# A change to a kernel

A Trainium2 kernel in raw Bass. Each change is traced through the code before it is run; then its result is given, and at the end why.

## The inputs

From the reference program:

~~~python
D_MODEL = 1024
BATCH = 1
SEQ = 512
DEPTH = 1
D_MIX = D_MODEL
N_GROUPS = 4
GROUP = D_MIX // N_GROUPS
HEAD_DIM = 64
LRU_BLOCKS = GROUP // HEAD_DIM
LRU_BLOCK_DIM = GROUP // LRU_BLOCKS
LRU_CONV = 4
LRU_C = 8.0
SC_CONV = 3
FOX_HEADS = GROUP // HEAD_DIM
NSA_HEADS = GROUP // HEAD_DIM
CMP_LEN = 32
CMP_STRIDE = 16
CMP_HIDDEN = 128
SLC_BLOCK = 64
SLC_TOPK = 16
WINDOW = 512
Q_BLOCK = 128
REL_BUCKETS = 32
REL_MAX_DIST = 128
D_FF = ((8 * D_MODEL // 3 + 255) // 256) * 256
NEG_INF = -1e30
BIG = 1e30
RMS_EPS = 1e-6
C_LRU_X = 0
C_LRU_G = C_LRU_X + GROUP
C_SC_B = C_LRU_G + GROUP
C_SC_C = C_SC_B + GROUP
C_SC_X = C_SC_C + GROUP
C_FOX_Q = C_SC_X + GROUP
C_FOX_K = C_FOX_Q + GROUP
C_FOX_V = C_FOX_K + GROUP
C_FOX_F = C_FOX_V + GROUP
C_NSA_Q = C_FOX_F + FOX_HEADS
C_NSA_KV = C_NSA_Q + GROUP
C_NSA_G = C_NSA_KV + 6 * HEAD_DIM
N_IN = C_NSA_G + 3 * NSA_HEADS
DEPTH_2 = 4
N_MIXERS = 3
GRID_W = 64
EPS = 1e-6
CONV_WIDTH = 31
NAT_HEADS = 16
NAT_MAX_KH = 8
NAT_KW = 16
def setup_inputs(seed=0):
    out = dict(first_inputs(seed))
    for name, value in second_inputs(seed + 1).items():
        if name != "x":
            out[name + "_2"] = value
    return out
def setup_inputs(seed=0):
    import zlib
    import numpy as np
    out = dict(_drawn_inputs(seed))
    spreads = {}
    factors = {'lru_b_gates': 8.0,
     'fox_f_bias': 27.944,
     'fox_qk_norm': 4.907,
     'nsa_qk_norm': 5.835,
     'nsa_gate_bias': 8.0,
     'norm_ffn': 3.622,
     'norm1_g_2': 2.846,
     'conv_b_in_2': 3.824,
     'conv_ln_g_2': 3.867,
     'conv_ln_b_2': 3.996,
     'nat_q_norm_g_2': 8.0,
     'nat_k_norm_g_2': 8.0,
     'nat_rpb_2': 50.414,
     'ret_gn_g_2': 26.617,
     'norm2_g_2': 5.169,
     'conv_dw_b_2': 3.264,
     'ffn_dw_b_2': 5.319}
    for name, (base, spread) in spreads.items():
        noise = np.random.default_rng([zlib.crc32(name.encode()), seed]).standard_normal(out[name].shape)
        drawn = base * np.exp(spread * noise) if base else spread * noise
        out[name] = __import__('jax').numpy.asarray(drawn.astype(out[name].dtype))
    for name, factor in factors.items():
        out[name] = (out[name] * factor).astype(out[name].dtype)
    return out
~~~

## The kernel

This version passes the check below. Parts that the changes do not touch are left out, as marked.

~~~python
import itertools
import math
from collections import deque
from contextlib import ExitStack
import numpy as np
import concourse.bass as bass
from concourse import mybir
T = 512
D = 1024
DC = 8
FFC = 22
EPS = 1e-6
# ... lines 13 to 15 left out
NRAW = 4
NSPLIT = 3
# ... lines 18 to 36 left out
    out, at = {}, 0
# ... lines 38 to 76 left out
    def __init__(self, aps, free=()):
        self.spare = deque((ap, free) for ap in aps)
    def get(self):
        return Slot(self, *self.spare.popleft())
class Slot:
    def __init__(self, ring, ap, free):
        self.ring, self.ap, self.free = ring, ap, free
# ... lines 84 to 88 left out
    def wait_ge(self, sem, value):
        if self.passed.get(id(sem), 0) < value:
            self.passed[id(sem)] = value
            self.e.wait_ge(sem, value)
class Count:
    def wait_ge(self, *a):
        return self
    def then_inc(self, *a):
        return self
# ... lines 98 to 102 left out
def build(nc, wst, xin, prm, cst, gatew, cmpw1, cmpw2, relm, natb, rope, dist, fgw, out):
# ... lines 104 to 107 left out
    MUL, ADD, SUB, MAX, MIN = ALU.mult, ALU.add, ALU.subtract, ALU.max, ALU.min
    AX = mybir.AxisListType.X
    with ExitStack() as ctx:
        def sb(name, shape, dt=f32):
# ... lines 112 to 119 left out
        RAW = sb("RAW", [128, NRAW, 1024])
        WH = sb("WH", [128, NSPLIT, 1024], f32r)
        WL = sb("WL", [128, NSPLIT, 1024], f32r)
        BI = sb("BI", [128, 4, ML])
# ... lines 124 to 135 left out
        TR, PR = sb("TR", [128, NTILE, T], f32r), sb("PR", [128, 2, 4, T], f32r)
# ... lines 137 to 142 left out
        first_in, fg_in = sem("first_in"), sem("fg_in")
# ... lines 144 to 146 left out
        dve_made, act_made, pool_made, pe_made = sem("dve_made"), sem("act_made"), sem("pool_made"), sem("pe_made")
        out_stored = sem("out_stored")
        counted, value = {}, {}
        def did(s, *events, by=1):
            n = counted.get(id(s), 0) + by
            counted[id(s)] = n
            for event in events:
                value[event] = (s, n)
            return s, by
        def at(event):
            return value.get(event, (None, 0)) if counted["dry"] else value[event]
# ... lines 158 to 181 left out
        def walk(steps):
            ids = itertools.count()
            def step(name, *args):
                i = next(ids)
                if name in steps:
                    steps[name](i, *args)
                return i
            tiles = Ring([TT[:, i, :] for i in range(NTILE)])
            rounded = {id(ap): TR[:, i, :] for i, (ap, _) in enumerate(tiles.spare)}
            pads = Ring([PD[:, i, :] for i in range(NPAD)])
            banks = Ring([p[:, :] for p in PSB])
            state = {"tile": 0, "loaded": 0, "split": 0, "small": 0, "beat": 0}
# ... lines 194 to 206 left out
            def split_block():
                if state["split"]:
                    load_block()
                step("split_block", state["split"])
                state["split"] += 1
            def take_tile():
                b, j = divmod(state["tile"], 8)
                if j == 0:
                    while state["split"] < min(b + (NSPLIT if b else 2), N_BLOCKS):
                        split_block()
                state["tile"] += 1
                return b, j, j == 7 or state["tile"] == N_TILES
# ... lines 219 to 224 stand in the diff
            load_block()
            for k in range(1, 8):
# ... lines 227 to 234 stand in the diff
            fetch(CST[:, 384:NCST], cst[:, 384:NCST], cst2_in, "cst2")
            for _ in range(NRAW - 3):
                load_block()
            for h in range(4):
                fetch(BI[:, h, :], relm[h, :, :], bias_in[h], ("rel_in", h))
            fetch(GW[:, :], gatew, gw_in, "gw")
            fetch(PRM[:, n1:NPRM], prm[:, n1:NPRM], prm2_in, "prm2")
            def later(fn, delay=3, first=False):
                due = state["tile"] + delay
                if not first:
                    bg.append((due, fn))
                    return
                n = len(soon)
                while n and soon[n - 1][0] > due:
                    n -= 1
                soon.insert(n, (due, fn))
# ... lines 251 to 316 left out
            def split_to(k, src, made, buf=None):
                i = step("split_to", k, src, made)
                if buf is not None:
                    buf.done((i, "lo"))
                return (HH[:, k, :], HL[:, k, :], (i, "lo"))
            def new_norm(name, first=0, by_col=False):
                return {"by_col": by_col, "gain": lambda k: pcol(name, first + k), "mv": [], "z": None}
            def norm_chunk(n, k, *x_made):
# ... lines 325 to 327 left out
                i = step("norm_chunk", k, n["by_col"], n["gain"](k), x_made, s.ap, s.free, n["sq"].ap, n.get("sum"))
                n["mv"].append((XH[:, k, :], XL[:, k, :], (i, "lo")))
# ... lines 330 to 334 left out
            def first_chunk(n, k):
                i = step("first_chunk", k, n["gain"](k), ("x", k))
                n["mv"].append((XH[:, k, :], XL[:, k, :], (i, "lo")))
# ... lines 338 to 367 left out
            def head_norm(buf, made, gain):
# ... lines 369 to 371 left out
                def go():
# ... lines 373 to 375 left out
                    j = step("head_gain", buf.ap, gain, bank.ap, (j, "rs"))
                    got.append((j, "hn"))
                    bank.done((j, "hn"))
                later(go, 5, first=True)
                return got
            def to_tokens(buf, made, dst):
# ... lines 382 to 388 left out
                later(go, first=True)
                return got
            def attend(units, every, beside={}):
# ... lines 392 to 440 left out
                def beat(n):
                    def f():
                        if 0 <= n - 3 < len(units):
                            values(n - 3)
                        if 0 <= n - 2 < len(units):
                            turn(n - 2)
                        if 0 <= n - 1 < len(units):
                            normalise(n - 1)
                        if n < len(units):
                            scores(n)
                        if n in beside:
                            beside[n]()
                    return f
                at0 = max(state["tile"] + 4, state["beat"])
                for n in range(len(units) + 3):
                    bg.append((at0 + every * n, beat(n)))
                state["beat"] = at0 + every * (len(units) + 3)
            step("set_eps")
            norm = new_norm("norm_mix")
            z, bank = tiles.get(), banks.get()
            cleared = step("clear", z.ap, ())
            i = step("warm", bank.ap, (), z.ap[:, 0:128], z.ap[:, 0:256], (cleared, "zero"), 5)
# ... lines 463 to 468 stand in the diff
                if k == 0:
                    step("split_first")
# ... lines 471 to 479 stand in the diff
            for h in range(2):
                later(lambda h=h: step("fg_mac", h, fw.ap, fb.ap, fb.free), 8 + 8 * h, first=True)
            fw.done("fg_mm")
            step("gain", G8[:, 0:1], pcol("fox_qk"), 0.125, "g8a", ())
            step("gain", G8[:, 1:2], pcol("nsa_qk"), 0.125, "g8b", ())
            n_mix = norm
            mixed = [None] * 8
            def out_norm(g, bufs, made):
                acc, s = tiles.get(), tiles.get()
                i = step("two_squares", acc.ap, acc.free, s.ap, s.free, bufs[0].ap, bufs[1].ap, made)
                s.done((i, "sum"))
                def go():
                    r = tiles.get()
                    q = rsqrt_of(r, acc, (i, "sum"), ones, 256)
                    def scale():
                        for c in range(2):
                            j = step("head_gain", bufs[c].ap, pcol("out_norm", 2 * g + c), r.ap, q)
                            mixed[OUT_ORDER.index(2 * g + c)] = split_to(2 * g + c, bufs[c].ap, (j, "hn"), bufs[c])
                        r.done((j, "hn"))
                    if g in (0, 2):
                        later(scale, 4, first=True)
                    else:
                        scale()
                later(go, {0: 8, 1: 8, 2: 6, 3: 3}[g], first=True)
            def lru_in(c, bank, made):
                pad, xc = pads.get(), tiles.get()
                step("clear", pad.ap[:, 0:3], pad.free)
# ... lines 507 to 511 left out
                if c == 1:
                    later(lru_gates, 8, first=True)
            def lru_gates():
# ... lines 515 to 523 left out
                for c, (xc, r, g, th, i) in enumerate(parts):
                    def roots(c=c, xc=xc, r=r, g=g, th=th, i=i):
# ... lines 526 to 532 left out
                        later(go, first=True)
                    later(roots, 2 + 4 * c, first=True)
            def lru_gate(c, bank, made):
# ... lines 536 to 544 left out
                later(go, first=True)
# ... lines 546 to 554 left out
                later(end, first=True)
# ... lines 556 to 561 left out
            def sc_x(c, bank, made):
                pad = pads.get()
                step("clear", pad.ap[:, 0:2], pad.free)
                z = scaled_in(bank.ap, bank, n_mix, made)
                cb = st["c", c][0]
                i = step("times_bank", pad.ap[:, 2:514], bank.ap, cb.ap, (z, st["c", c][1]))
                i = step("taps", bank.ap, (), bank.ap, pad.ap, (i, "m"), "sc_conv_w", c, 2, 3, 0.0)
                pad.done((i, "taps"))
                bb, b_made = st["b", c]
                i = step("times_bank", cb.ap, bank.ap, bb.ap, ((i, "taps"), b_made))
                bank.done((i, "m"))
                bb.done((i, "m"))
                st["yb", c] = (cb, (i, "m"))
                if c == 1:
# ... lines 576 to 583 stand in the diff
                    bank = banks.get()
                    i = step("forget", f.ap, z, bank.ap, bank.free, t.ap, t.free, fz.ap, (fz_clear, "zero"))
                    f.done((i, "mm"))
                    bank.done((i, "y"))
                    t.done((i, "f"))
                    st["gt"] = (i, "gt")
                    st["forget"] = (i, "f")
                def total():
                    bank, one = banks.get(), tiles.get()
                    i = step("forget_sum", fz.ap, st["forget"], bank.ap, bank.free, one.ap[c4], one.free, cbuf.ap[c4],
                             cbuf.free)
                    fz.done((i, "tr"))
                    for y in (bank, one):
                        y.done("cum")
                later(fold, 3, first=True)
                later(total, 10, first=True)
# ... lines 600 to 608 left out
            def fox(j, bank, made):
# ... lines 610 to 634 left out
                attend([dict(q=q.ap, k=[k.ap, k.ap], made=(qt, kt), u=u, W=128 * (u + 1), extra=(extra, cum_made),
# ... lines 636 to 639 left out
            def nsa_kv(j, bank, made):
                b = tiles.get()
                z = scaled(b.ap, bank, n_mix, made, b.free)
                if j == 0:
# ... lines 644 to 646 left out
                        def f():
                            s = blk[l0 // 8]
                            i = step("cmp_block", l0, b.ap, z, s.ap, s.free)
                            laid[l0] = (i, "blk")
                            if l0 == 24:
                                b.done((i, "blk"))
                        return f
                    def product(l0):
                        def f():
                            if l0 == 0:
                                st["cb"] = banks.get()
                            bk = st["cb"]
                            i = step("cmp_product", l0, bk.ap, bk.free, blk[l0 // 8].ap, laid[l0])
                            if l0 < 24:
                                return
                            hid = tiles.get()
                            j = step("cmp_gelu", hid.ap, hid.free, bk.ap, (i, "mm"))
                            bk.done((j, "f"))
                            st["hid"] = (hid, (j, "f"))
                            for s in blk:
                                s.done((i, "mm"))
                            for k in range(8):
                                fetch(X[:, k, :], xin[k, :, :], x_in[k], ("x_back", k), (i, "mm"))
# ... lines 670 to 690 left out
                    for l0 in range(0, 32, 8):
                        later(block(l0), 2 + l0 // 2, first=True)
                    for l0 in range(0, 32, 8):
                        later(product(l0), 22 + l0 // 8)
                    later(go, 28)
                elif j == 1:
# ... lines 697 to 699 left out
                    def swap():
                        for p in range(2):
                            fetch(half(other.ap, 1 - p), half(b.ap, p), swap_in, "swapped", got[0], *other.free)
                    later(swap, 7, first=True)
# ... lines 704 to 706 left out
            def nsa_q(c, bank, made):
# ... lines 708 to 755 left out
                for u in (3, 2, 1, 0):
                    for br in range(2):
                        units.append(dict(
                            q=b.ap, k=[kb.ap, other.ap] if br == 0 else [other.ap, kb.ap], made=(qt, kt, swapped), u=u,
                            W=128 * (u + 1), extra=None, bias=[causal(BI[:, 2 * c + p, :], u) for p in range(2)],
                            bias_made=(("rel_in", 2 * c), ("rel_in", 2 * c + 1)),
                            gate=lambda u=u, br=br: [GT[:, u, n:n + 1] for n in (4 + 4 * br + 2 * c, 5 + 4 * br + 2 * c)],
                            gate_made=lambda: (st["gt"],),
                            v=lambda j, br=br: [vt.ap[:, 128 * j + 64 * br:128 * j + 64 * br + 64]] * 2, v_made=(vtok,),
                            ob=out, start=(u, br) == (3, 0), stop=False, after=after if (u, br) == (0, 1) else None))
                attend(units, (4, 3)[c], {1: cmp_scores, 4: cmp_soft, 6: cmp_turn, 10: cmp_values})
            MIX = ([(fox, j) for j in range(6)] + [(nsa_kv, j) for j in range(3)]
                   + [(nsa_q, 0), (nsa_q, 1)] + [(lru_in, 0), (lru_in, 1), (lru_gate, 0), (lru_gate, 1)]
# ... lines 769 to 777 stand in the diff
            norm_end(norm)
            def residual(nxt, x_back=False):
                def evac(m, bank, made):
                    x_made = add_x(bank, m, made, *((("x_back", m),) if x_back else ()))
                    if nxt is not None:
                        norm_chunk(nxt, m, x_made)
                return evac
            def ffn(norm, nxt, layer, final=False):
                hid = {}
                cur = {}
                def pair(m, b, made):
# ... lines 789 to 791 left out
                    else:
# ... lines 793 to 795 left out
                        hid[m // 2] = split_to(m // 2, b.ap, (i, "m"), b)
# ... lines 797 to 799 left out
                def conv(m, bank, made, off):
                    ch = (off + m // 2) + (22 if m % 2 == 0 else 0)
                    pad = pads.get()
                    step("clear", pad.ap[:, 0:1], pad.free)
                    step("clear", pad.ap[:, 513:514], ())
# ... lines 805 to 812 left out
                    else:
# ... lines 814 to 816 left out
                        hid[m // 2] = split_to(m // 2, b.ap, (j, "m"), b)
                fn = plain if layer is None else conv
                for n, (a, b) in enumerate(FF_PARTS):
                    hid.clear()
# ... lines 821 to 827 left out
                    if final:
                        def end(m, bank, made):
                            x_made = add_x(bank, m, made)
                            fetch(out[m, :, :], X[:, m, :], out_stored, ("out", m), x_made)
# ... lines 832 to 834 left out
            step("gain", G8[:, 2:3], pcol("nat_q"), 0.125, "g8c", ("prm2",))
# ... lines 836 to 846 left out
            def conv_layer(norm, nxt, ci, bias_free):
# ... lines 848 to 858 left out
                def pool_taps(ch, a, b):
                    j0 = taps_pe(ch["c"])
                    for n in range(a, b):
                        s = stage.get()
                        before = ch["first"].ap if n == 1 else ch["po"].ap
                        i = step("pool_tap", s.ap, (ch["u"], *s.free, *ch["po"].free), ch["pad"].ap[:, j0 + n:j0 + n + T],
# ... lines 865 to 881 left out
                def finish(ch):
# ... lines 883 to 897 left out
                    if c == 0:
                        later(pivot, 13, first=True)
                        later(pivot_sum, 20, first=True)
                        cur["four"] = banks.get()
                        return
                    if c == 1:
                        for k in range(2):
                            o, made = outs[k]
                            outs[k] = (o, (step("less_pivot", o.ap, cur["four"].ap, made, ("pivot_sum", ci)), "o"))
                            later(lambda k=k: square(k), 13, first=True)
                    elif c < 7:
                        later(lambda: square(c), 4 if c == 5 else 13, first=True)
                    if c in (1, 3, 5):
                        later(lambda: add_four(c - 1), 13 if c == 5 else 20, first=True)
# ... lines 912 to 948 left out
                def evac(m, bank, made):
                    c = m // 2
                    n_four = 4 * FOURS[c]
                    if m % 2 == 0:
# ... lines 953 to 959 left out
                        later(gate, 3, first=True)
# ... lines 961 to 966 left out
                    step("clear", pad.ap[:, 0:15], pad.free)
                    step("clear", pad.ap[:, 527:542], ())
# ... lines 969 to 975 left out
                    ch = cur["ch"] = dict(c=c, pad=pad, u=(i, "u"), own=banks.get(), acc=banks.get(), po=stage.get(),
# ... lines 977 to 980 left out
                    for x in range(4):
                        rows = pad.ap[32 * x:32 * x + 32, 0:width]
                        shifts = bass.AP(rows.tensor, rows.offset, [rows.ap[0], [1, 4], [1, width]])
                        if c == 7 and x > 1:
                            step("fetch_act", four.ap[:, x, 0:width], shifts, fours_in2, ("fours2", ci), (ch["u"], *four.free))
                            continue
                        fetch(four.ap[:, x, 0:width], shifts, fours_in, fours, ch["u"], *four.free)
# ... lines 988 to 1000 left out
                    later(pe_taps, 14, first=True)
# ... lines 1002 to 1015 left out
                split_block()
# ... lines 1017 to 1038 left out
                for k, (o, _) in enumerate(outs):
# ... lines 1040 to 1047 left out
                    y.done((i, "lo"))
                    mv.append((HH[:, k, :], HL[:, k, :], (i, "lo")))
# ... lines 1050 to 1054 left out
            def nat_layer(norm, nxt, bias_free):
                mv = [None] * 8
                cur = {}
                slot_free = [bias_free] * 4
# ... lines 1059 to 1061 left out
                def start():
# ... lines 1063 to 1068 left out
                    later(turn, 6, first=True)
                def to_values(t, bank, made):
# ... lines 1071 to 1079 left out
                    fetch(s.ap[0:64, :], above.ap[64:128, :], shift_in, event, above_made, *s.free)
                    fetch(s.ap[64:128, :], below.ap[0:64, :], shift_in, event, below_made)
                    cur["v1"].append(s)
                def evac(m, bank, made):
# ... lines 1084 to 1086 left out
                    if kind == 0:
                        for h in (2 * c, 2 * c + 1):
                            fetch(BI[:, h % 4, 0:3 * NKEY], natb[h, :, :], bias_in[h % 4], ("nat_in", h),
                                  *slot_free[h % 4])
# ... lines 1091 to 1098 left out
                    def scores(n):
                        us = (2 * n, 2 * n + 1)
                        pair = banks.get(), banks.get()
                        ss = spread.get(), spread.get()
                        mx, nm, sm, rc = small(4), small(4), small(4), small(4)
                        bias = [[BI[:, (2 * c + p) % 4, NKEY * x:NKEY * x + NKEY] for p in range(2)]
                                for x in ((0, 1), (1, 2))[n]]
                        i = step("nat_scores", q.ap, k.ap, (qt[0], kt[0]), us, [x.ap for x in pair],
                                 [y for x in pair for y in x.free], [s.ap for s in ss], [y for s in ss for y in s.free],
                                 bias, 2 * c, mx, nm, sm)
                        for p in range(2):
                            pair[p].done((i, "max", 1, p))
                        st["max"] = (i, "max", 1, 1)
                        if n == 1:
                            q.done(st["max"])
                            k.done(st["max"])
                        flight[n] = (ss, sm, rc, (i, "exp"))
                    def normalise(n):
                        ss, sm, rc, made = flight[n]
                        i = step("nat_normalise", [s.ap for s in ss], sm, rc, made)
                        flight[n] = (ss, i)
                    def turn(n):
                        ss, i0 = flight[n]
                        bks, slots = (banks.get(), banks.get()), (turned.get(), turned.get())
                        i = step("nat_turn", [s.ap for s in ss], i0, [x.ap for x in slots],
                                 [y for x in slots for y in x.free], [x.ap for x in bks], [y for x in bks for y in x.free])
                        for m in range(2):
                            ss[m].done((i, "tr", m))
                            bks[m].done((i, "pt", m))
                        flight[n] = (slots, i)
                    def values(n):
                        if n == 0:
                            cur["ob"] = banks.get()
                        slots, i0 = flight.pop(n)
                        ob = cur["ob"]
                        at_head = [128 * (c % 4) + 64 * p for p in range(2)]
                        v = [[[x.ap[:, y:y + 64] for x in blocks[u]] for y in at_head]
                             for u in (2 * n, 2 * n + 1)]
                        i = step("nat_values", ob.ap, 2 * n, v, [x.ap for x in slots], i0,
                                 (*v_made, *(ob.free if n == 0 else ())))
                        for m in range(2):
                            slots[m].done((i, "pv"))
                        if n == 0:
                            return
                        for h in (2 * c, 2 * c + 1):
                            slot_free[h % 4] = (st["max"],)
                        if c % 4 == 3:
                            for x in (*v0, *v1):
                                x.done((i, "pv"))
                        pt_free[0] = pt_free[1] = ((i, "pv"),)
                        y = tiles.get()
                        i = step("copy_out", y.ap.rearrange("p (r c) -> p r c", c=64),
                                 ob.ap.rearrange("p (c r) -> p r c", r=8), ((i, "pv"), *y.free))
                        ob.done((i, "y"))
                        mv[c] = split_to(c, y.ap, (i, "y"), y)
                    def beat(n):
                        def f():
                            if 0 <= n - 3 < 2:
                                values(n - 3)
                            if 0 <= n - 2 < 2:
                                turn(n - 2)
                            if 0 <= n - 1 < 2:
                                normalise(n - 1)
                            if n < 2:
# ... lines 1163 to 1172 stand in the diff
                norm_end(norm)
                i = step("ret_gains", *(small(8) for _ in range(6)))
                st["lg"] = (i, "lg")
                linear(mv, 8, residual(nxt), wide=WIDE, late=7)
                return (st["max"],)
            def ret_layer(norm, nxt, bias_free):
                fetch(cosv, rope[0, :, :], bias_in[1], "cos", *bias_free)
                fetch(sinv, rope[1, :, :], bias_in[2], "sin", *bias_free)
                fetch(dv, dist, bias_in[3], "dist", *bias_free)
# ... lines 1182 to 1184 left out
                def start():
# ... lines 1186 to 1193 left out
                    later(turn, 8)
                def head(h):
# ... lines 1196 to 1199 left out
                    later(decay, 20)
                    def halves():
                        hi, lo = tiles.get(), tiles.get()
                        return hi, lo, rounded[id(hi.ap)], rounded[id(lo.ap)], (*hi.free, *lo.free)
# ... lines 1204 to 1219 left out
                    def scores(j):
                        def f():
                            bank = banks.get()
                            i = step("ret_scores", j, [x[2:4] for x in qk], cur["qk"], bank.ap, bank.free,
                                     (st["dm"], *pt_free[0], *pt_free[1]))
                            bank.done((i, "lo"))
                            if j == 3:
                                cur["p"] = (i, "lo")
                                dm_free[0] = ((i, "p"),)
                                for hi, lo, *_ in qk:
                                    hi.done((i, "mm"))
                                    lo.done((i, "mm"))
                        return f
                    def to_values(t, bank, made):
                        hi, lo, *parts = halves()
                        i = step("to_values", *parts, bank.ap, rt[:, t:t + 1], (made, st["rt"]))
                        bank.done((i, "lo"))
                        vts.append((hi, lo, parts, (i, "lo")))
                    def values(u):
# ... lines 1239 to 1242 left out
                        if u == 3:
                            pt_free[0] = pt_free[1] = ((i, "mm"),)
                            for hi, lo, *_ in vts:
                                hi.done((i, "mm"))
                                lo.done((i, "mm"))
# ... lines 1248 to 1254 left out
                    def beat(u):
                        def f():
                            if u == 0:
                                cur["mv"], cur["rs"] = small(8), small(4)
                            if u < 4:
                                values(u)
                            if u > 0:
                                centre(u - 1)
                        return f
# ... lines 1264 to 1270 left out
                    def finish(c):
                        def f():
                            bank = banks.get()
                            os = [cur["o", u] for u in range(4)]
                            g, g_made = gs[c]
                            i = step("ret_out", c, [o.ap for o, _ in os], os[3][1], bank.ap, bank.free, g.ap, g_made,
                                     pcol("ret_gn", 4 * h + c))
                            bank.done((i, "m"))
                            mvs[4 * (h % 2) + c] = split_to(4 * (h % 2) + c, g.ap, (i, "m"), g)
                            if c == 3:
                                for o, _ in os:
                                    o.done((i, "tr"))
                        return f
                    linear(norm["mv"], 4, rotate, mid=start if h == 0 else None, pace=1)
                    for j in range(4):
                        later(scores(j), 10 + 4 * j)
                    by_tokens(norm["mv"], to_values)
                    for u in range(5):
                        later(beat(u), 6 + 4 * u)
                    linear(norm["mv"], 4, gate, pace=1)
                    later(silus, 0 if h == 3 else 2)
                    for c in range(4):
                        later(finish(c), (64 if h == 2 else 0) + 4 + 2 * c)
# ... lines 1294 to 1312 left out
        def tensor(e):
            w = Waits(e)
            def mac(i, o, after, first, last, b, j, h, l, events):
                wh, wl = (x[:, b % NSPLIT, 128 * j:128 * j + 128] for x in (WH, WL))
                for event in after:
                    w.wait_ge(*at(event))
                w.wait_ge(*at("lo_first" if b == 0 and j < 4 else ("lo", b)))
# ... lines 1320 to 1324 left out
            def mac_tokens(i, o, after, first, last, b, j, t, h, l, events):
                wh, wl = (x[:, b % NSPLIT, 128 * j:128 * j + 512] for x in (WH, WL))
# ... lines 1327 to 1329 left out
                w.wait_ge(*at(("lo", b)))
# ... lines 1331 to 1365 left out
            def pair_turn(i, sp, n, made, tp, bank_free, parts, slot_free):
# ... lines 1367 to 1392 left out
            def nat_turn(i, ss, i0, slots, slot_free, bks, bank_free):
# ... lines 1394 to 1418 left out
            def fg_mac(i, h, fw, o, o_free):
# ... lines 1420 to 1423 left out
                for x in range(4):
                    k = 4 * h + x
                    w.wait_ge(*at(("x", k)))
                    t = e.matmul(o[32 * x:32 * x + 32, :], fw[:, 32 * k:32 * k + 32], X[:, k, :], start=h == 0, stop=h == 1)
                t.then_inc(*did(pe_made, *(("fg_mm",) if h else ())))
            def forget(i, f, z, bank, bank_free, t, t_free, fz, cleared):
# ... lines 1430 to 1437 left out
            def forget_sum(i, fz, made, bank, bank_free, one, one_free, cbuf, free):
# ... lines 1439 to 1441 left out
                for u in range(4):
                    t = e.transpose(bank[c4, 128 * u:128 * u + 128], fz[:, 68 * u:68 * u + 68], ident)
# ... lines 1444 to 1567 left out
            def ret_out(i, c, os, made, bank, bank_free, g, g_made, gain):
# ... lines 1569 to 1574 left out
            walk(dict(
# ... lines 1576 to 1580 left out
        def scalar(e):
# ... lines 1582 to 1588 left out
            def fetch_act(i, dst, src, s, event, after):
# ... lines 1590 to 1592 left out
            def split_first(i):
                w.wait_ge(*at("raw_first"))
                e.activation(WH[:, 0, 0:512], RAW[:, 0, 0:512], ACT.Copy).then_inc(*did(hi_made, "hi_first"))
            def split_block(i, b):
                w.wait_ge(*at(("raw", b)))
                if b >= NSPLIT:
                    w.wait_ge(*at(("used", b - NSPLIT)))
                if b == 0:
                    e.activation(WH[:, 0, 512:1024], RAW[:, 0, 512:1024], ACT.Copy).then_inc(*did(hi_made, ("hi", 0)))
                    return
                e.activation(WH[:, b % NSPLIT, :], RAW[:, b % NRAW, :], ACT.Copy).then_inc(*did(hi_made, ("hi", b)))
            def split_to(i, k, src, made):
                w.wait_ge(*at(made))
                e.activation(HH[:, k, :], src, ACT.Copy).then_inc(*did(act_made, (i, "hi")))
            def norm_chunk(i, k, by_col, gain, x_made, s, s_free, sq, total):
# ... lines 1608 to 1613 left out
            def first_chunk(i, k, gain, x_in):
                w.wait_ge(*at("prm"))
                w.wait_ge(*at(x_in))
                e.activation(XH[:, k, :], X[:, k, :], ACT.Copy, scale=gain).then_inc(*did(act_made, (i, "hi")))
# ... lines 1618 to 1654 left out
            def pair_turn(i, sp, n, made, tp, bank_free, parts, slot_free):
                for event in slot_free:
# ... lines 1657 to 1668 left out
            def nat_turn(i, ss, i0, slots, slot_free, bks, bank_free):
                for event in slot_free:
# ... lines 1671 to 1732 left out
            def forget(i, f, z, bank, bank_free, t, t_free, fz, cleared):
# ... lines 1734 to 1781 left out
            def pool_tap(i, s, after, src, gain, bias, po, first, po_made):
                for event in after:
                    w.wait_ge(*at(event))
                if bias is None:
                    t = e.activation(s, src, ACT.Copy, scale=gain)
                else:
                    t = e.activation(s, src, ACT.Identity, scale=gain, bias=bias)
# ... lines 1789 to 1811 left out
            def ln_out(i, k, o, made, y, y_free, gain, bias):
# ... lines 1813 to 1816 left out
                e.activation(y, o, ACT.Silu, scale=gain, bias=bias).then_inc(*did(act_made, (i, "silu")))
                w.wait_ge(*at((i, "silu")))
                e.activation(HH[:, k, :], y, ACT.Copy).then_inc(*did(act_made, (i, "hi")))
# ... lines 1820 to 1828 left out
            def rotate_2(i, bank1, bank2, c, a, free, made, i0, pair):
                for n, (hi, lo, hi_free) in enumerate(pair):
# ... lines 1831 to 1833 left out
                    e.activation(hi, (bank1, bank2)[n], ACT.Copy).then_inc(*did(act_made, (i, ("hi1", "hi2")[n])))
            def ret_scores(i, j, qk, qk_made, bank, bank_free, after):
                w.wait_ge(*at((i, "p")))
                e.activation(PR[:, 0, j, :], bank, ACT.Copy).then_inc(*did(act_made, (i, "hi")))
            def to_values(i, hi, lo, free, bank, rt, after):
                for event in (*free, *after):
                    w.wait_ge(*at(event))
                e.activation(hi, bank, ACT.Copy, scale=rt).then_inc(*did(act_made, (i, "hi")))
# ... lines 1842 to 1847 left out
            walk(dict(
                fetch_act=fetch_act, split_first=split_first, split_block=split_block, first_chunk=first_chunk,
                first_square=first_square, split_to=split_to, norm_chunk=norm_chunk, rsqrt=rsqrt, square=square,
# ... lines 1851 to 1853 left out
                cmp_scores=cmp_scores, cmp_turn=cmp_turn, diagonals=diagonals, pool_tap=pool_tap,
                tables=tables, pivot=pivot, pick=pick, mean_square=mean_square, ln_rsqrt=ln_rsqrt, ln_out=ln_out, ret_gains=ret_gains, decay=decay,
                rotate_2=rotate_2, ret_scores=ret_scores, to_values=to_values, ret_values=ret_values))
        def vector(e):
            w = Waits(e)
            def set_eps(i):
                e.memset(eps, EPS).then_inc(*did(dve_made, "eps"))
            def gain(i, o, src, factor, event, after):
# ... lines 1862 to 1864 left out
            def clear(i, o, free):
# ... lines 1866 to 1868 left out
            def norm_chunk(i, k, by_col, gain, x_made, s, s_free, sq, total):
# ... lines 1870 to 1872 left out
                for event in x_made:
                    w.wait_ge(*at(event))
                e.tensor_scalar(xh, x, gain, None, MUL).then_inc(*did(dve_made, (i, "hi")))
                w.wait_ge(*at((i, "hi")))
                e.scalar_tensor_tensor(xl, x, gain, xh.bitcast(f32), MUL, SUB).then_inc(*did(dve_made, (i, "lo")))
                if k:
                    w.wait_ge(*at((i, "sq")))
                    w.wait_ge(*at(total))
                    e.tensor_tensor(sq, sq, s, ADD).then_inc(*did(dve_made, (i, "sum")))
            def split_first(i):
# ... lines 1883 to 1888 stand in the diff
                    *did(dve_made, (i, "lo")))
            def first_square(i, k, s, s_free, bank, sq, total):
                if k:
                    w.wait_ge(*at((i, "sq")))
                    w.wait_ge(*at(total))
                    e.tensor_tensor(sq if k == 7 else bank, bank, s, ADD).then_inc(*did(dve_made, (i, "sum")))
            def add_x(i, m, bank, made):
                for event in made:
                    w.wait_ge(*at(event))
# ... lines 1898 to 1906 left out
            def head_gain(i, b, gain, r, r_made):
                w.wait_ge(*at(r_made))
                e.scalar_tensor_tensor(b, b, gain, r, MUL, MUL).then_inc(*did(dve_made, (i, "hn")))
# ... lines 1910 to 1974 left out
            def decay_gains(i):
# ... lines 1976 to 1980 left out
                e.tensor_scalar(c_w, c_u, 1.0, 1e-30, SUB, ADD).then_inc(*did(dve_made, "lru_w"))
# ... lines 1982 to 2005 left out
            def lru_scan(i, xc, r, g, th, j):
                w.wait_ge(*at((j, "l2")))
                e.tensor_tensor(th, th, xc, SUB).then_inc(*did(dve_made, (i, "less")))
# ... lines 2009 to 2012 left out
            def forget(i, f, z, bank, bank_free, t, t_free, fz, cleared):
# ... lines 2014 to 2029 left out
                e.tensor_scalar(wt, u, 1.0, 1e-30, SUB, ADD).then_inc(*did(dve_made, (i, "w")))
# ... lines 2031 to 2047 left out
                parts = fz[:, 0:272].rearrange("p (u c) -> p u c", u=4)
                e.tensor_tensor(parts[:, :, 0:4], four(l, 0, 4), four(low, 0, 4), SUB).then_inc(
                    *did(dve_made, (i, "f0")))
                e.tensor_tensor(parts[:, :, 64:68], four(l, 0, 4), four(low, 0, 4), SUB).then_inc(
                    *did(dve_made, (i, "f")))
            def forget_sum(i, fz, made, bank, bank_free, one, one_free, cbuf, free):
# ... lines 2054 to 2093 left out
            def cmp_scores(i, c, q, made, sc, sc_free, b0, b0_free, b1, b1_free, mx):
# ... lines 2095 to 2109 left out
                e.tensor_tensor(pr, pr, mx.unsqueeze(2).to_broadcast([128, 8, 31]), SUB).then_inc(
# ... lines 2111 to 2175 left out
            def ln_rsqrt(i, var, t, rs, squares):
                w.wait_ge(*at((rs, "t")))
                w.wait_ge(*at(squares))
                e.scalar_tensor_tensor(var, var, 1.0 / D, t, MUL, SUB).then_inc(*did(dve_made, (rs, "v")))
# ... lines 2180 to 2187 left out
            def ln_out(i, k, o, made, y, y_free, gain, bias):
                w.wait_ge(*at((i, "hi")))
                e.tensor_tensor(HL[:, k, :], y, HH[:, k, :].bitcast(f32), SUB).then_inc(*did(dve_made, (i, "lo")))
            def ret_gains(i, e_, u, l, w_, lg, nl):
# ... lines 2192 to 2194 left out
                e.tensor_scalar(w_, u, 1.0, 1e-30, SUB, ADD).then_inc(*did(dve_made, (i, "w")))
# ... lines 2196 to 2235 left out
            def rotate_2(i, bank1, bank2, c, a, free, made, i0, pair):
# ... lines 2237 to 2243 left out
                e.tensor_tensor(bank1, bank1, a, SUB).then_inc(*did(dve_made, (i, "x1")))
                w.wait_ge(*at((i, "x2c")))
                e.tensor_tensor(bank2, bank2, c, ADD).then_inc(*did(dve_made, (i, "x2")))
                for n, (hi, lo, _) in enumerate(pair):
                    w.wait_ge(*at((i, ("hi1", "hi2")[n])))
                    e.tensor_tensor(lo, (bank1, bank2)[n], hi.bitcast(f32), SUB).then_inc(
                        *did(dve_made, (i, ("lo1", "lo2")[n])))
            def ret_scores(i, j, qk, qk_made, bank, bank_free, after):
# ... lines 2252 to 2256 left out
                w.wait_ge(*at((i, "hi")))
                e.tensor_tensor(PR[:, 1, j, :], bank, PR[:, 0, j, :].bitcast(f32), SUB).then_inc(
                    *did(dve_made, (i, "lo")))
            def to_values(i, hi, lo, free, bank, rt, after):
                w.wait_ge(*at((i, "hi")))
                e.scalar_tensor_tensor(lo, bank, rt, hi.bitcast(f32), MUL, SUB).then_inc(*did(dve_made, (i, "lo")))
            def ret_values(i, u, v, made, bank, bank_free, s6, mv, rs):
                w.wait_ge(*at((i, "mm")))
                e.bn_stats(s6, bank).then_inc(*did(dve_made, (i, "six")))
                w.wait_ge(*at((i, "six")))
                e.bn_aggr(mv, s6).then_inc(*did(dve_made, (i, "stats")))
            def ret_centre(i, o, bank, mean, rs, after):
                for event in after:
                    w.wait_ge(*at(event))
                e.tensor_scalar(o, bank, mean, rs, SUB, MUL).then_inc(*did(dve_made, (i, "o")))
            def ret_out(i, c, os, made, bank, bank_free, g, g_made, gain):
                w.wait_ge(*at(g_made))
# ... lines 2274 to 2280 stand in the diff
                times=times, times_bank=times_bank, decay_gains=decay_gains, lru_roots=lru_roots, lru_scan=lru_scan,
                forget=forget, forget_sum=forget_sum, copy_out=copy_out,
                cmp_block=cmp_block, cmp_kv=cmp_kv, cmp_norm=cmp_norm, cmp_scores=cmp_scores, cmp_soft=cmp_soft,
                ffn_taps=ffn_taps, gated=gated, dve_taps=dve_taps, join=join, join_last=join_last, less_pivot=less_pivot, ln_rsqrt=ln_rsqrt, center=center, ln_scale=ln_scale,
                ln_out=ln_out, ret_gains=ret_gains, decay=decay,
                rope_scale=rope_scale, rs_tokens=rs_tokens, rotate_1=rotate_1, rotate_2=rotate_2,
                ret_scores=ret_scores, to_values=to_values, ret_values=ret_values, ret_centre=ret_centre, ret_out=ret_out))
# ... lines 2288 to 2293 stand in the diff
                                    SUB).then_inc(*did(lo_made, ("lo", 0)))
                    return
                e.tensor_tensor(WL[:, b % NSPLIT, :], RAW[:, b % NRAW, :], WH[:, b % NSPLIT, :].bitcast(f32),
                                SUB).then_inc(*did(lo_made, ("lo", b)))
            def split_to(i, k, src, made):
                w.wait_ge(*at((i, "hi")))
                e.tensor_tensor(HL[:, k, :], src, HH[:, k, :].bitcast(f32), SUB).then_inc(*did(pool_made, (i, "lo")))
            def pool_tap(i, s, after, src, gain, bias, po, first, po_made):
                if first is not None:
                    w.wait_ge(*at((i, "t")))
# ... lines 2304 to 2316 stand in the diff
                for x in after:
                    w.wait_ge(*at(x))
                e.dma_start(dst, src).then_inc(*did(s, event, by=16))
            def load_block(i, b):
                if b >= NRAW:
                    w.wait_ge(*at(("lo", b - NRAW)))
                    if b == NRAW:
                        w.wait_ge(*at("lo_first"))
                n = 512 if b == 0 else 0
                e.dma_start(RAW[:, b % NRAW, n:1024], wst[b, :, n:1024]).then_inc(
# ... lines 2327 to 2330 left out
            walk(dict(fetch=fetch, load_block=load_block, hold_loads=hold_loads))
# ... lines 2332 to 2335 left out
        counted.clear()
# ... lines 2337 to 2376 left out
def kernel(**inp):
# ... lines 2378 to 2391 left out
    fgw = np.zeros((8, 128, 32), f32)
    fgw[:, :, 0:4] = w_in[:, 2048:2052].reshape(8, 128, 4)
    fgw[:, :, 4:16] = w_in[:, 2692:2704].reshape(8, 128, 12)
# ... lines 2395 to 2433 left out
    at = 0
# ... lines 2435 to 2495 left out
    row, col = np.arange(128) % 8, np.arange(128) // 8
# ... lines 2497 to 2500 left out
        first = np.clip(qc - 8, 0, 48)
# ... lines 2502 to 2505 left out
    arrays = {
        "wst": wst, "xin": np.ascontiguousarray(g["x"][0].T).reshape(8, 128, T), "prm": prm, "cst": cst,
        "gatew": gatew.reshape(128, 512), "cmpw1": cmpw1, "cmpw2": cmpw2, "relm": relm, "natb": natb,
        "rope": rope, "dist": rdist, "fgw": np.ascontiguousarray(fgw.transpose(1, 0, 2)).reshape(128, 256),
# ... lines 2510 to 2516 left out
~~~

## The check

Each version is built for the chip and then run in the instruction-level simulator with its race detector on. The run must end, and the outputs must be finite and agree with the reference within bounds. A version can fail by a data race, a semaphore race, a deadlock, NaN or inf, wrong values, a read of memory that it has not written, or a refusal by the build. The simulator fills memory that was never written with NaN and refuses most reads of bytes that still belong to an earlier tile.

## Change 1, to the kernel above

~~~diff
--- before.py
+++ after.py
@@ -219,6 +219,8 @@
             def fetch(dst, src, s, event, *after):
                 step("fetch", dst, src, s, event, after)
             step("fetch_act", PRM[:, 0:n1], prm[:, 0:n1], prm_in, "prm", ())
+            fw = tiles.get()
+            step("fetch_act", fw.ap[:, 0:256], fgw, fg_in, "fg_in", ())
             step("tables")
             fetch(X[:, 0, :], xin[0, :, :], x_in[0], ("x", 0))
             fetch(RAW[:, 0, 0:512], wst[0, :, 0:512], first_in, "raw_first")
@@ -227,8 +229,6 @@
                 fetch(X[:, k, :], xin[k, :, :], x_in[k], ("x", k))
                 if k == 4:
                     load_block()
-            fw = tiles.get()
-            fetch(fw.ap[:, 0:256], fgw, fg_in, "fg_in")
             load_block()
             fetch(CST[:, 0:384], cst[:, 0:384], cst_in, "cst")
             fetch(W2[:, :], cmpw2, w2_in, "w2")
@@ -463,6 +463,7 @@
             bank.done((i, "mm"))
             z.done((i, "mm"))
             total = banks.get()
+            step("fg_gain", fw.ap[:, 0:256])
             norm["sq"] = tiles.get()
             for k in range(8):
                 first_chunk(norm, k)
@@ -471,9 +472,8 @@
                 if k in (1, 3):
                     split_block()
                 first_square(norm, k, total)
-                if k == 1:
-                    step("fg_gain", fw.ap[:, 0:256])
             total.done(norm["sum"])
+            step("hold_pool", norm["mv"][7][2])
             split_block()
             fetch(W1, cmpw1, w1_in, "w1", norm["sum"], norm["mv"][7][2], "fg_mm")
             fb = banks.get()
@@ -576,8 +576,8 @@
                     out_norm(1, [st["yb", 0][0], cb], [st["yb", 0][1], (i, "m")])
             def fg():
                 f, t, fz = (tiles.get() for _ in range(3))
+                fz_clear = step("clear", fz.ap[:, 0:272], fz.free)
                 z = scaled(f.ap, fb, n_mix, "fg_mm", f.free)
-                fz_clear = step("clear", fz.ap[:, 0:272], fz.free)
                 cbuf = tiles.get()
                 st["cum"] = (cbuf, "cum")
                 def fold():
@@ -769,9 +769,9 @@
                    + [(f, c) for c in range(2) for f in (sc_b, sc_c, sc_x)])
             def mix_evac(m, bank, made):
                 f, arg = MIX[m]
-                f(arg, bank, made)
                 if m == 0:
                     fg()
+                f(arg, bank, made)
                 if m == 5:
                     step("decay_gains")
             linear(norm["mv"], 21, mix_evac, mid=lambda: norm_stats(norm), pace=1, wide=2, late=8, room=4)
@@ -1163,10 +1163,10 @@
                                 scores(n)
                         return f
                     for n in range(5):
-                        later(beat(n), 9 + 3 * n)
+                        later(beat(n), 9 + 4 * n)
                 for half in range(2):
                     if half == 0:
-                        later(start, 8, first=True)
+                        later(start, 20, first=True)
                     cur.update(half=half, v0=[], v1=[])
                     by_tokens(norm["mv"], to_values)
                     linear(norm["mv"], 8, evac, pace=1, room=4)
@@ -1883,6 +1883,11 @@
                 w.wait_ge(*at("hi_first"))
                 e.tensor_tensor(WL[:, 0, 0:512], RAW[:, 0, 0:512], WH[:, 0, 0:512].bitcast(f32), SUB).then_inc(
                     *did(dve_made, "lo_first"))
+            def split_block(i, b):
+                if b == 1:
+                    w.wait_ge(*at(("hi", 1)))
+                    e.tensor_tensor(WL[:, 1, :], RAW[:, 1, :], WH[:, 1, :].bitcast(f32), SUB).then_inc(
+                        *did(dve_made, ("lo", 1)))
             def first_chunk(i, k, gain, x_in):
                 w.wait_ge(*at((i, "hi")))
                 e.scalar_tensor_tensor(XL[:, k, :], X[:, k, :], gain, XH[:, k, :].bitcast(f32), MUL, SUB).then_inc(
@@ -2274,7 +2279,7 @@
                 w.wait_ge(*at((i, "tr")))
                 e.scalar_tensor_tensor(g, bank, gain, g, MUL, MUL).then_inc(*did(dve_made, (i, "m")))
             walk(dict(
-                set_eps=set_eps, gain=gain, clear=clear, norm_chunk=norm_chunk, split_first=split_first,
+                set_eps=set_eps, gain=gain, clear=clear, norm_chunk=norm_chunk, split_first=split_first, split_block=split_block,
                 first_chunk=first_chunk, first_square=first_square, add_x=add_x, scaled=scaled,
                 head_gain=head_gain, nat_tokens=nat_tokens, pair_scores=pair_scores, pair_normalise=pair_normalise, nat_scores=nat_scores, nat_normalise=nat_normalise,
                 two_squares=two_squares, taps=taps,
@@ -2288,6 +2293,8 @@
         def gpsimd(e):
             w = Waits(e)
             def split_block(i, b):
+                if b == 1:
+                    return
                 w.wait_ge(*at(("hi", b)))
                 if b == 0:
                     e.tensor_tensor(WL[:, 0, 512:1024], RAW[:, 0, 512:1024], WH[:, 0, 512:1024].bitcast(f32),
@@ -2304,13 +2311,15 @@
                     if po_made is not None:
                         w.wait_ge(*at(po_made))
                     e.tensor_tensor(po, first, s, ADD).then_inc(*did(pool_made, (i, "add")))
+            def hold_pool(i, rounded):
+                w.wait_ge(*at(rounded))
             def fg_gain(i, fw):
                 w.wait_ge(*at("prm"))
                 w.wait_ge(*at("fg_in"))
                 gain = PRM[:, POFF["norm_mix"]:POFF["norm_mix"] + 8].unsqueeze(2).to_broadcast([128, 8, 32])
                 parts = fw.rearrange("p (k c) -> p k c", k=8)
                 e.tensor_tensor(parts, parts, gain, MUL).then_inc(*did(pool_made, "fg_w"))
-            walk(dict(split_block=split_block, split_to=split_to, pool_tap=pool_tap, fg_gain=fg_gain))
+            walk(dict(split_block=split_block, split_to=split_to, pool_tap=pool_tap, fg_gain=fg_gain, hold_pool=hold_pool))
         def sync(e):
             w = Waits(e)
             def fetch(i, dst, src, s, event, after):
~~~

### Trace

1. The hunks in order.
 - `fw = tiles.get()` and the `fgw` load move to the top, and the load moves from `fetch` to `fetch_act` (semaphore `fg_in`).
 - The old fetch is removed.
 - `fg_gain` (Pool, `fw.ap[:, 0:256]`) moves ahead of the first-chunk loop.
 - The old `fg_gain` is removed and `hold_pool` is added after the loop.
 - In `fg`, the clear of `fz` precedes `scaled` of `f`.
 - In `mix_evac`, `fg()` runs before `f(arg, bank, made)` at m = 0.
 - In the nat layer, beats go from 9+3n to 9+4n and `start` from 8 to 20.
 - `vector` gains a `split_block` that acts for b = 1 (`WL[:, 1, :]`, event `("lo", 1)` on `dve_made`) and is registered.
 - Pool returns for b = 1; `hold_pool` is defined and registered.

2. `fw` load. No other `tiles.get()` is printed between the new place and the old, so the tile is still the first of the ring, with `free` equal to `()`. The event name is unchanged and the call matches `fetch_act(i, dst, src, s, event, after)`, the form the PRM load already uses. A DMA issued from ACT is a legal HWDGE load. Could a consumer read early? `fg_gain` has `w.wait_ge(*at("prm"))` and `w.wait_ge(*at("fg_in"))`. Closed.

3. `fg_gain` earlier on Pool. The Pool stream becomes `fg_gain`, block 0, nothing for block 1, `hold_pool`, block 2. Both its waits are met by ACT-issued DMAs without Pool's help. Its event `fg_w` keeps its name; the wait at the head of `fg_mac` is in left-out lines, and its program position only became later relative to the producer. No cycle.

4. `hold_pool`. Its argument `norm["mv"][7][2]` exists after eight `first_chunk` calls and names a `dve_made` value. Could DVE need Pool's block 2 before chunk 7? DVE needs ACT's `hi` and `sq` values, `raw` 0 and 1, and X; block 1's `lo` is now its own. The only load gated in that stretch is block 4, which waits `("lo", 0)` and `lo_first`, both ahead of the hold. Closed.

5. Block 1 on DVE. The write is `WL[:, 1, :]` from `RAW[:, 1, :]` and `WH[:, 1, :].bitcast(f32)`, after `("hi", 1)`, the same form as `split_first`. ACT's `hi` follows `("raw", 1)`, so RAW has landed.
 PE waits `*at(("lo", b))` per block, which now resolves to `(dve_made, n)`. `did` counts on each semaphore separately, so `lo_made` is 1 after block 0 and 2 after block 2, and the waits look these up.
 RAW reuse: load 5 waits `("lo", 1)`. WL reuse: block 4 goes to slot 1 after `hi` 4, which ACT gives after `("used", 1)`, which PE gives after `lo` 1. Each semaphore keeps one compute producer here. Closed.

6. `fg` order. The tile order inside `fg` is the same, and the clear waits `fz.free`. Moving `fg()` before `fox(0)` changes which slots later users get, but each `get` carries its slot's own `free` list. Could DVE block on `fg_mm` while PE needs `fox(0)`? `fg_mac` h = 1 is queued with delay 16 and `first=True`. The pacing lines are left out; the printed code shows no PE instruction before it that needs the m = 0 evacuation. No fault shown.

7. Nat `start` at 20. `start` queues `turn` 6 later, at 26. One half's value pass uses 512 columns of weights per chunk, 4 tiles each, 8 chunks: 32 tiles. 26 is below 32, so `turn` still comes before `to_values` if tiles are counted that way. The body of `start` is left out; no fault shown.

8. Nat beats. The dues after a pair's key evacuation at tile T were 9, 12, 15, 18, 21 and become 9, 13, 17, 21, 25. The last beat runs `values(1)`, which holds `slot_free[h % 4] = (st["max"],)`. That line is what later bias loads wait on:
 `fetch(BI[:, h % 4, 0:3 * NKEY], natb[h, :, :], bias_in[h % 4], ("nat_in", h), *slot_free[h % 4])` at `kind == 0`.
 Question: is `slot_free` set before the load that reuses the slot?

9. By hand. `linear(norm["mv"], 8, evac, ...)` covers four pairs per half, one q and one k each, 8 weight tiles per output, with no `wide` argument. The default width is in left-out lines; taking one output at a time, as the explicit `wide=2` elsewhere suggests, evacuations are 8 tiles apart.
 Pair c = 0 has k at m = 1, tile T. Pair 1 has q at T+8 and k at T+16. Pair 2 has q at m = 4, tile T+24, and loads heads 4 and 5 into slots 0 and 1, those of heads 0 and 1.
 Before the change `values(1)` of pair 0 was due at T+21, three tiles earlier. After it, T+25, one tile later. A constant evacuation lag shifts both alike.
 So at m = 4 `slot_free[0]` is still `bias_free` from the previous layer. For pair 3 (q at T+40 against `values(1)` of pair 1 at T+41) it repeats.

10. Does anything else order the load after pair 0's reads? The reads are the DVE bias reads in `nat_scores`, through `BI[:, (2 * c + p) % 4, ...]`, with beats at T+9 and T+13. The load is on the sync queue, which otherwise waits in `load_block`.
 At the start of block B, splits go to B+2 and the load then waits for about `lo` B+1, whose `hi` hangs on `used` B-2 and on ACT's place at about T+8 in program order. Neither covers scores(1) at T+13.
 PE depends on that maximum only through `turn(1)`, now at T+21, and sync does not wait for a block that ends after it before the load at T+24. Other printed sync fetches in that stretch are pair 1's bias loads at T+8, with stale events too. Nothing printed orders the DMA write after the DVE read.

11. Other effects of the spacing. `values(1)` of pair c and `scores(0)` of pair c+1 are both due at T+25; equal dues keep queue order, so `st["max"]` is still pair c's and `cur["ob"]` is not replaced early. Closed.

12. Weighing. The start-up hunks close by the per-block waits. The beat spacing pushes the write of `slot_free` past the q evacuation two pairs on, so a DMA overwrites BI slots with no wait on the last score reads. The accesses are unordered. The forecast is a data race on BI in the nat layer; the remaining doubt is the default width and pacing in left-out lines.

Verdict before the run: it fails with a data race (chance of passing: 27 in 100).

### Result

The version failed with a data race.

~~~text
RaceCondition: Single-core race (core 0)
WRITE(BI) without proper synchronization with prior op READ(BI) which is DVE instruction #1030, but this WRITE is only synchronized with DVE instructions through #1024. The current op is SDMA packets on HWDGE queue of SP (qSPDynamicHW) engines 0,1,2,3,4,5,6,7,8,9,10,11,12,13,14,15 (#268 on engine 0).
Prior Instruction I-3101 : DVE TENSOR_TENSOR_REDUCE_ADD_MAX out=[dt.float32@PT_set+512:[[4096, 128], [1, 256]], dt.float32@SM_set+114:[[160, 128], [1, 1]]] in=[dt.float32@PS0_set+256:[[512, 128], [1, 256]], dt.float32@BI_set+256:[[3584, 128], [1, 256]], -300000000000000000000000000000000000000, 1] isa_opcode=174 verify=True op_name=TENSOR_TENSOR_REDUCE_ADD_MAX rd1_en=True subdim=0 shape=CustomDveShape.TTSS imm2=0.0 row=1 perf_max=0 stateful=False 
Current Instruction I-553 :  SP DMACopy out=[dt.float32@BI_set:[[3584, 128], [1, 768]]] in=[dt.float32@natb_set+393216:[[768, 128], [1, 768]]] queue=qSPDynamicHW mode=Copy oob_is_err=True cce_op=AluOpType.bypass single_packet=False ant_dge_precooked=True  update:S[bias_in0]+=16
~~~

## Trying a fix

Steps 9 and 10 found this: natb_set+393216 is 4·128·768, head 4, loaded on bias_in0 over slot 0 while DVE #1030 reads BI_set+256, ordered only through #1024. The load needs pair 0's maximum; recording it in scores(1) supplies that and keeps the new spacing.

~~~diff
--- before.py
+++ after.py
@@ -1113,4 +1113,6 @@
                             q.done(st["max"])
                             k.done(st["max"])
+                            for h in (2 * c, 2 * c + 1):
+                                slot_free[h % 4] = (st["max"],)
                         flight[n] = (ss, sm, rc, (i, "exp"))
                     def normalise(n):
@@ -1141,6 +1143,4 @@
                         if n == 0:
                             return
-                        for h in (2 * c, 2 * c + 1):
-                            slot_free[h % 4] = (st["max"],)
                         if c % 4 == 3:
                             for x in (*v0, *v1):
~~~

scores(1) is due at T+13 and the load two pairs on at T+24, so the load now waits for the last maximum of the pair that used its slot. Both slots of every pair are covered, and the same wait orders the next bias_in increment. Slots and counts of the rings do not move, and the DVE work waited for comes earlier in the walk, so no cycle is expected. A second fault of the start-up or start hunks may still be hidden. Chance of passing: 86 in 100.

The patched version passed the check.

The run confirms that recording the maximum in `scores(1)` removes the race, and no second fault showed; it was not run on a chip. The patch cures the fault and gives up no part of the change. The forecast's T+24 rests on the left-out default width. Going back to `9 + 3 * n` would be another place to mend, but would undo the new spacing. The two hunks were tested only together.

## Why change 1 failed

The rule comes from the message: the write must be ordered after the prior read of the same bytes. The Trainium skill's overview calls unsynchronised concurrent access a real hazard, so a chip could read head 4's bias for head 0; whether the timing does it is not run. In the kernel before the change the late assignment was protected by spacing alone, likely three tiles at the default width.

The trace in hindsight. The forecast of a data race was right, and step 9 decided it. It assumed the default width, which is left out, as the step said.

One phrase in step 10 is false: "with stale events too". In the first half slots 2 and 3 have no earlier nat user, so `bias_free` is the right guard for pair 1's loads. Step 10's "only through `turn(1)`" is too strong as well: `pair[p].done((i, "max", 1, p))` also puts that event in the free list of the score banks, so a later user of those banks is handed it too. The message shows that no such path ordered this load.

Steps 6 and 7 rested partly on left-out pacing and the body of `start`. The patched version leaves those edits alone and passes the check.

To carry over. When a change respaces delayed steps, compare the issue position of each step that records a buffer's release event with that of the next load that looks it up; recording the event with the last read, as the repair does, makes it earlier. Where the event is recorded in the step that holds that read, as in the repair, that step must still come before the lookup in the walk, so a spacing that pushed `scores(1)` past the load would bring the fault back.
